# A change to a kernel

A Trainium2 kernel in raw Bass. Each change is traced through the code before it is run; then its result is given, and at the end why.

## The inputs

From the reference program:

~~~python
D_MODEL = 1024
BATCH = 1
SEQ = 256
DEPTH = 2
DEC_BATCH = 8
DEC_SEQ = 1
PAST_LEN = 1024
PAGE_SIZE = 128
CONV_W = D_MODEL // 4
CONV_K = 31
POOL_W = D_MODEL // 4
POOL_WINDOWS = (2, 4, 8, 16)
POOL_GROUPS = len(POOL_WINDOWS)
POOL_GW = POOL_W // POOL_GROUPS
POOL_BUF = max(POOL_WINDOWS) - 1
HEAD_DIM = 64
ATTN_W = D_MODEL - CONV_W - POOL_W
N_HEADS = ATTN_W // HEAD_DIM
N_KV_HEADS = 2
IDX_HEADS = 4
IDX_DIM = 64
INDEX_TOPK = 256
ROPE_THETA = 500000.0
ROPE_FRAC = 4
Q_BLOCK = 128
D_FF = 2816
D_MIX = CONV_W + POOL_W + ATTN_W
NORM_EPS = 1e-6
IN_SPLITS = (2 * CONV_W, POOL_W, ATTN_W, N_KV_HEADS * HEAD_DIM, N_KV_HEADS * HEAD_DIM,
             IDX_HEADS * IDX_DIM, IDX_DIM, IDX_HEADS)
D_IN = sum(IN_SPLITS)
kernel_name = 'hymba_conv_pool_dsa_decoder_step'
~~~

The reference program's inputs, by name, type and shape:

~~~text
x_prompt: float32 [1, 256, 1024]
x_sample: float32 [8, 1, 1024]
cache_k: float32 [2, 80, 128, 2, 64]
cache_v: float32 [2, 80, 128, 2, 64]
cache_kidx: float32 [2, 80, 128, 64]
state_conv: float32 [2, 8, 30, 256]
state_pool: float32 [2, 8, 15, 256]
page_table: int32 [8, 8]
ffn1_norm_pre: float32 [2, 1024]
ffn1_w_gate: float32 [2, 1024, 2816]
ffn1_w_up: float32 [2, 1024, 2816]
ffn1_w_down: float32 [2, 2816, 1024]
ffn1_norm_post: float32 [2, 1024]
mix_norm_pre: float32 [2, 1024]
w_in: float32 [2, 1024, 1860]
conv_dw: float32 [2, 31, 256]
conv_dw_bias: float32 [2, 256]
conv_ln_gain: float32 [2, 256]
conv_ln_bias: float32 [2, 256]
conv_pw: float32 [2, 256, 256]
pool_w: float32 [2, 4, 64, 64]
pool_scale: float32 [2, 256]
w_out: float32 [2, 1024, 1024]
mix_norm_post: float32 [2, 1024]
ffn2_norm_pre: float32 [2, 1024]
ffn2_w_gate: float32 [2, 1024, 2816]
ffn2_w_up: float32 [2, 1024, 2816]
ffn2_w_down: float32 [2, 2816, 1024]
ffn2_norm_post: float32 [2, 1024]
~~~

## The kernel

This version passes the check below. Parts that the changes do not touch are left out, as marked.

~~~python
from contextlib import ExitStack
import numpy as np
import concourse.bass as bass
from concourse import mybir
F32, F32R, I32 = mybir.dt.float32, mybir.dt.float32r, mybir.dt.int32
AL = mybir.AluOpType
ACT = mybir.ActivationFunctionType
AX = mybir.AxisListType
D, DFF, DEPTH = 1024, 2816, 2
NP, NB = 256, 8
NT = NP + NB
KD, KF = D // 128, DFF // 128
HD, NH, IH = 64, 8, 4
PAGE, NPG = 128, 8
# ... lines 15 to 19 left out
U_FFN = 3 * KF
N_IN, N_OUT = 16, 8
U_MIX = U_FFN
U_FFN2 = U_MIX + N_IN + N_OUT
# ... lines 24 to 29 stand in the diff
NPAR = PSC + 2
C_ID, C_PERM, C_DUP, C_DUPP, C_SWAP, C_ONE = (128 * i for i in range(6))
C_COS = 768
C_SIN = C_COS + NT
# ... lines 34 to 40 left out
SHIFTS = (27, 23, 19, 15, 11, 7, 3, 0)
NS = PAST + 1
ORDER = (0, 1, 7, 2, 3, 4, 5, 6)
WARM = 9
BIG = 1e30
TAKEN = -2e38
SIGNALS = dict(
# ... lines 48 to 54 stand in the diff
    s_p=4, s_masked=4, p_exp=4, p_norm=4, p_t=8, p_tc=8, o_p=4, o_hi=4, o_lo=4,
    s_s=1, s_smax=1, p_sexp=1, p_snorm=1, p_st=1, p_stc=1, k_used=8, v_used=2, o_sc=1, o_st=1, o_ms=1,
    o_shi=1, o_slo=1, dg=1,
    tanh=2, glu=2, stack=1, diag=2, conv=1, c_part=4, c_fold=1, conv_p=1, c_sum=1, c_cent=1, c_sq=1, c_var=1, c_rms=1, c_norm=1, c_silu=1,
# ... lines 59 to 62 left out
FIRST = dict(y_new=8, w_hi=3, w_lo=3, x_hi=8, x_lo=8, sq_pre=8, mm_pre=8, rms_pre=1, rstd=1,
             unit_done=1, gs=1, us=1, mid=1, h_lo=1)
def build(nc, xT, wts, par, cst, ptab, digits, kT, vC, kxT, scT, spT,
          yT, okT, ovT, okiT, ocP, ocS, opP, opS):
    ctx = ExitStack()
    with ctx:
        at = [nc.sbuf_base + 64 - nc.sbuf_base % 64]
        def place(name, shape, dt, where=at):
            n = 4 * int(np.prod(shape[1:]))
            t = nc.alloc_sbuf_tensor_at(name, shape, dt, offset=where[0])
            where[0] += -(-n // 32) * 32
            assert where[0] <= nc.sbuf_usable_end, (name, where[0])
            return t
        raw = place("raw", [128, RAW, 1024], F32)
        w_hi = place("w_hi", [128, SPLIT, 1024], F32R)
        w_lo = place("w_lo", [128, SPLIT, 1024], F32R)
        h = place("h", [128, KD, NT], F32)
        x_hi = place("x_hi", [128, KD, NT], F32R)
        y_at, vx_at = [at[0]], [at[0] - 4 * KD * NT]
        x_lo = place("x_lo", [128, KD, NT], F32R)
        y = place("y", [128, KD, NT], F32, y_at)
        vx = place("vx", [128, NB - KV, PAST], F32, vx_at)
        assert vx_at[0] <= at[0]
# ... lines 86 to 91 stand in the diff
        s_sq = [at[0]]
        sq = place("sq", [128, KD, NT], F32)
        s_gs0, s_gs = at[0], [at[0]]
        gs = place("gs", [128, 3, NT], F32)
        us = place("us", [128, 3, NT], F32)
        gs_end = at[0]
        rstd_post = place("rstd_post", [128, NT], F32)
        rstd = place("rstd", [128, NT], F32)
        junk = place("junk", [128, 8], F32)
        pars = place("pars", [128, NPAR], F32)
# ... lines 102 to 104 left out
        s_kx = [at[0]]
        s_dg = [at[0]]
        kx = place("kx", [128, 4, PAST], F32)
        kx_end = at[0]
# ... lines 109 to 112 left out
        LA = place("LA", [128, 2 * 136], F32)
        LQ = place("LQ", [128, 4, 32], F32)
        gp = place("gp", [128, 2, 30 + NP], F32)
        pp = place("pp", [128, 2, PB + NP], F32)
# ... lines 117 to 122 stand in the diff
        ak = place("ak", [128, NT], F32, s1)
        av = place("av", [128, NT], F32, s1)
        X = place("X", [128, NS], F32, s1)
        crs = place("crs", [128, NT], F32, s1)
# ... lines 127 to 174 left out
        PS = ctx.enter_context(nc.psum_tensor("PS", [128, 8, 512], F32))
        sem = {n: ctx.enter_context(nc.semaphore(n)) for n in SIGNALS}
        raw_full = [ctx.enter_context(nc.semaphore(f"raw_full{i}")) for i in range(RAW)]
# ... lines 178 to 191 left out
        def at_layer(L, name, k):
            return L * SIGNALS[name] + (k + FIRST.get(name, 0))
        ffn_loop = (KF - 1) // 3
# ... lines 195 to 201 stand in the diff
                    wts[bass.ds(i * RAW + n, 1)].rearrange("a p n -> p (a n)")
                sp.dma_start(raw[:, n % RAW, :], src).then_inc(raw_full[n % RAW], 16)
            def page(n):
                return sp.value_load(tab[0:1, n:n + 1] if isinstance(n, int) else tab[0:1, bass.ds(n, 1)], min_val=0, max_val=kT.shape[1] - 1)
            def cache(src, L, q, g, at):
                sp.dma_start(kv[:, q, bass.ds(g * PAGE, PAGE)] if not isinstance(g, int) else
                             kv[:, q, g * PAGE:g * PAGE + PAGE],
                             src[L, bass.ds(at, 1)].rearrange("b p n -> (b p) n")) \
                    .then_inc(kv_full[q], 16)
            def batch(src, L, q, places, name, k):
                sp.wait_ge(sem[name], at_layer(L, name, k))
                for g in range(NPG):
                    cache(src, L, q, g, places[g])
            def first_values(L, q, places):
                for g in range(NPG):
                    sp.dma_start(vx[:, q, g * PAGE:g * PAGE + PAGE],
                                 vC[L, bass.ds(places[2 * q][g], 1)].rearrange("b p n -> (b p) n")).then_inc(vx_full, 16)
            sp.dma_start(pars[:, :], par[0]).then_inc(inputs, 16)
            sp.dma_start(h[:, :, :], xT).then_inc(inputs, 16)
            sp.dma_start(con[:, C_ONE:C_COS], cst[:, C_ONE:C_COS]).then_inc(inputs, 16)
            for n in range(4):
                unit(n)
            sp.dma_start(con[:, 0:C_ONE], cst[:, 0:C_ONE]).then_inc(tables, 16)
            sp.dma_start(con[:, C_COS:C_WXM], cst[:, C_COS:C_WXM]).then_inc(tables, 16)
            sp.dma_start(tab[:, :], ptab).then_inc(tables, 16)
            for n in range(4, RAW):
                unit(n)
            sp.wait_ge(tables, 48)
            for L in range(DEPTH):
                n = L * UNITS + RAW
# ... lines 232 to 235 left out
                with sp.Fori(0, NPG) as g:
                    for j in range(RAW):
                        unit(n + j, g)
                    for b in range(NB):
                        half = slice(64 * (b % 2), 64 * (b % 2) + 64)
                        sp.dma_start(kx[half, b // 2, bass.ds(g * PAGE, PAGE)],
                                     kxT[L, bass.ds(page(g + b * NPG), 1)].rearrange("b p n -> (b p) n")) \
                            .then_inc(kx_full, 16)
                n += NPG * RAW
                with sp.Fori(0, NPG // 2) as i:
                    for j in range(RAW):
                        unit(n + j, i)
# ... lines 248 to 250 left out
                n += NPG // 2 * RAW
                end = L * UNITS + U_MIX + 21
                for n in range(n, end):
                    unit(n)
                    if n >= end - 6:
                        read((1, 3, 5, 7, 0, 2)[n - end + 6])
                sp.wait_ge(sem["unit_done"], at_layer(L, "unit_done", U_MIX + N_IN - 1))
# ... lines 258 to 263 left out
                for n in range(end, L * UNITS + U_FFN2):
                    unit(n)
                n = L * UNITS + U_FFN2
                last = (L + 1) * UNITS + (RAW if L + 1 < DEPTH else TAIL)
                with sp.Fori(0, (last - n) // RAW) as i:
                    for j in range(RAW):
                        unit(n + j, i)
                for n in range(last - (last - n) % RAW, last):
                    unit(n)
            for i, d in enumerate(ORDER):
                sp.wait_ge(sem["h_new"], at_layer(DEPTH - 1, "h_new", SIGNALS["h_new"] - KD + i + 1))
                sp.dma_start(yT[:, d, :], h[:, d, :]).then_inc(result, 16)
            sp.wait_ge(result, KD * 16)
# ... lines 277 to 290 stand in the diff
                for i, d in enumerate(ORDER):
                    act.wait_ge(sem["h_new"], at_layer(L, "h_new", k0 + i + 1))
                    act.activation(x_hi[:, d, :], h[:, d, :], ACT.Copy,
                                   scale=pars[:, gain + d:gain + d + 1]).then_inc(sem["x_hi"], 1)
                    act.activation(sq[:, d, :], h[:, d, :], ACT.Square).then_inc(sem["sq_pre"], 1)
                split(L, u)
                act.wait_ge(sem["mm_pre"], at_layer(L, "mm_pre", k0 + KD))
                act.activation(rstd[:, :], PS[:, 7, 0:NT], ACT.Sqrt,
                               scale=1.0 / D, bias=epsb[:, 0:1]).then_inc(sem["rms_pre"], 1)
            def post(L, n, nxt):
                for d in range(KD):
                    if n == 1:
                        act.wait_ge(sem["unit_done"], at_layer(L, "unit_done", U_MIX + N_IN + d + 1))
                    elif d < KD - 1:
                        act.wait_ge(sem["y_done"], at_layer(L, "y_done", 7 * (n // 2) + d + 1))
                    else:
                        act.wait_ge(sem["unit_done"], at_layer(L, "unit_done", U_FFN if n == 0 else UNITS))
                    if d == 0:
                        act.activation(y[:, 0, :], PS[:, 0, 0:NT], ACT.Copy).then_inc(sem["y_out"], 1)
                    act.activation(sq[:, d, :], PS[:, d, 0:NT], ACT.Square).then_inc(sem["sq_post"], 1)
                split(L, (U_FFN, U_FFN2, UNITS)[n] + 1)
                act.wait_ge(sem["mm_post"], at_layer(L, "mm_post", n + 1))
                four, at = (1, 0) if n == 1 else (4, 1)
                act.activation(rstd_post[:, :], PS[:, 0, 0:NT], ACT.Sqrt,
                               scale=four / D, bias=epsb[:, at:at + 1]).then_inc(sem["rms_post"], 1)
                pre(L, 8 * n, nxt, (U_FFN, U_FFN2, UNITS)[n] + 2)
                warm(1 + n, ACT.Tanh if n == 0 else ACT.Silu)
            def ffn(L, u0, f0):
# ... lines 319 to 321 left out
                def hi(f, k, i=0):
                    act.wait_ge(sem["mid"], at_layer(L, "mid", i * 3 + (f0 + f + 1)))
                    out = h_hi[:, k, :] if isinstance(k, int) else h_hi[:, bass.ds(k, 1), :]
                    act.activation(out, us[:, f % 3, :], ACT.Copy).then_inc(sem["h_hi"], 1)
# ... lines 326 to 341 left out
            def mixer(L):
                u0 = U_MIX
                def tanh(c):
                    act.wait_ge(sem["chunk"], at_layer(L, "chunk", 5 + 2 * c))
# ... lines 346 to 350 left out
                for n, (bank, out) in enumerate(((4, relu[:, 0:2, :]), (5, relu[:, 2:4, :]),
# ... lines 352 to 355 left out
                        ACT.Relu, scale=SCALE).then_inc(sem["idx_relu"], 1)
                split(L, u0 + 8)
                tanh(1)
# ... lines 359 to 374 stand in the diff
                    act.activation(pp[:, c, PB:], xp[:, c, 0:NP], ACT.Copy)
                    ins = act.activation(stp[:, c, :, PB], xp[:, c, NP:], ACT.Copy)
                ins.then_inc(sem["pool_c"], 1)
                act.wait_ge(sem["conv"], at_layer(L, "conv", 1))
                for i, bank in enumerate(CONV_BANKS):
                    act.activation(cpart[:, i, :], PS[:, bank, :], ACT.Copy).then_inc(sem["c_part"], 1)
                act.wait_ge(sem["c_fold"], at_layer(L, "c_fold", 1))
                for c in range(2):
                    ins = act.activation(cacc[:, c, 0:NP], PS[:, 7, NP * c:NP * c + NP], ACT.Identity,
                                         bias=pars[:, DWB + c:DWB + c + 1])
                ins.then_inc(sem["conv_p"], 1)
                def exps(j):
                    act.wait_ge(sem["s_masked"], at_layer(L, "s_masked", j + 1))
                    for a in range(2):
                        for b, (lo, hi) in enumerate(((0, 256), (256, 384))):
# ... lines 390 to 395 left out
                for j in range(4):
                    if j < 3:
                        exps(j + 1)
                    for a in range(2):
# ... lines 400 to 402 left out
                        act.activation(pT[:, a, :], PS[:, (7, 0)[a], 0:384], ACT.Copy).then_inc(sem["p_tc"], 1)
                    act.wait_ge(sem["o_p"], at_layer(L, "o_p", j + 1))
                    act.activation(h_hi[:, 4 + j, 0:NP], PS[:, 1, 0:NP], ACT.Copy).then_inc(sem["o_hi"], 1)
# ... lines 406 to 413 left out
                act.activation(pTs[:, :, :].rearrange("p c (q r) -> p c q r", q=4),
                               PS[:, 6:8, :].rearrange("p a b -> p (a b)").rearrange(
                                   "p (c q x) -> p c q x", c=NPG, q=4)[:, :, :, 0:16], ACT.Copy).then_inc(sem["p_stc"], 1)
                act.wait_ge(sem["c_norm"], at_layer(L, "c_norm", 1))
                for c in range(2):
                    ins = act.activation(cacc[:, c, :], cacc[:, c, :], ACT.Silu,
                                         scale=pars[:, LNG + c:LNG + c + 1], bias=pars[:, LNB + c:LNB + c + 1])
                ins.then_inc(sem["c_silu"], 1)
                act.wait_ge(sem["c_silu"], at_layer(L, "c_silu", 1))
                act.activation(cp_hi[:, :, :], cacc[:, :, :], ACT.Copy).then_inc(sem["c_hi"], 1)
                act.wait_ge(sem["pool_y"], at_layer(L, "pool_y", 1))
                act.activation(pl_hi[:, :, :], pw[:, :, :], ACT.Copy).then_inc(sem["pl_hi"], 1)
                act.wait_ge(sem["c_out"], at_layer(L, "c_out", 1))
                act.activation(h_hi[:, 0:2, :], PS[:, 4:6, 0:NT], ACT.Copy).then_inc(sem["c_ohi"], 1)
                act.wait_ge(sem["unit_done"], at_layer(L, "unit_done", u0 + N_IN))
                for c in range(2):
                    ins = act.activation(h_hi[:, 2 + c, :], PS[:, 6 + c, 0:NT], ACT.Copy,
                                         scale=pars[:, PSC + c:PSC + c + 1])
                ins.then_inc(sem["pl_ohi"], 1)
                act.wait_ge(sem["v_used"], at_layer(L, "v_used", 2))
                for q in range(4):
                    ins = act.activation(osb[32 * q:32 * q + 8, :, :], PS[32 * q:32 * q + 8, 2:4, 0:128], ACT.Copy)
# ... lines 436 to 438 left out
                act.activation(h_hi[:, 4:8, NP:], ms[:, :, :], ACT.Copy).then_inc(sem["o_shi"], 1)
# ... lines 440 to 444 left out
            for u in range(TAIL):
                act.wait_ge(raw_full[u], 16)
                act.activation(w_hi[:, u, :], raw[:, u, :], ACT.Copy).then_inc(sem["w_hi"], 1)
            for d in ORDER:
                act.activation(x_hi[:, d, :], h[:, d, :], ACT.Copy,
                               scale=pars[:, PRE1 + d:PRE1 + d + 1]).then_inc(sem["x_hi"], 1)
                act.activation(sq[:, d, :], h[:, d, :], ACT.Square).then_inc(sem["sq_pre"], 1)
            act.wait_ge(sem["mm_pre"], KD)
            act.activation(rstd[:, :], PS[:, 7, 0:NT], ACT.Sqrt, scale=1.0 / D,
                           bias=epsb[:, 0:1]).then_inc(sem["rms_pre"], 1)
            with act.Fori(0, DEPTH) as L:
                ffn(L, 0, 0)
                post(L, 0, PREM)
# ... lines 458 to 462 left out
        def _(dve):
            tt, ts, stt = dve.tensor_tensor, dve.tensor_scalar, dve.scalar_tensor_tensor
            def split(L, u, i=0):
                raw_ready(dve, L, u, i)
# ... lines 467 to 473 stand in the diff
                stt(x_lo[:, d, :], h[:, d, :], pars[:, gain + d:gain + d + 1],
                    x_hi[:, d, :].bitcast(F32), AL.mult, AL.subtract).then_inc(sem["x_lo"], 1)
            steps = [0]
# ... lines 477 to 482 left out
            def post(L, n, gain, nxt):
                for d in range(0, KD, 2):
                    dve.wait_ge(sem["sq_post"], at_layer(L, "sq_post", 8 * n + d + 2))
                    tt(sq[:, d, :], sq[:, d, :], sq[:, d + 1, :], AL.add).then_inc(sem["y_sum"], 1)
                split(L, (U_FFN, U_FFN2, UNITS)[n] + 1)
                dve.wait_ge(sem["rms_post"], at_layer(L, "rms_post", n + 1))
                after(L, step(L, dve.reciprocal(rstd_post[:, :], rstd_post[:, :])))
                for i in range(KD + 2):
                    if i < KD:
                        d = ORDER[i]
                        stt(y[:, d, :], PS[:, d, 0:NT] if d else y[:, d, :], pars[:, gain + d:gain + d + 1],
                            rstd_post[:, :], AL.mult, AL.mult).then_inc(sem["y_new"], 1)
                    if i > 1:
                        pre_lo(L, 8 * n, i - 2, nxt)
                split(L, (U_FFN, U_FFN2, UNITS)[n] + 2)
                dve.wait_ge(sem["rms_pre"], at_layer(L, "rms_pre", n + 1))
                dve.reciprocal(rstd[:, :], rstd[:, :]).then_inc(sem["rstd"], 1)
            def ffn(L, n, u0, f0):
                def gate(f, i=0):
                    dve.wait_ge(sem["unit_done"], at_layer(L, "unit_done", i * RAW + (u0 + 2 * f + 1)))
                    if not isinstance(i, int):
                        dve.wait_ge(sem["mid"], at_layer(L, "mid", i * 3 + (f0 + max(f - 2, 0))))
                    tt(gs[:, f % 3, :], PS[:, 2 * (f % 3), 0:NT], rstd[:, :], AL.mult).then_inc(sem["gs"], 1)
                def up(f, i=0):
                    dve.wait_ge(sem["unit_done"], at_layer(L, "unit_done", i * RAW + (u0 + 2 * f + 2)))
                    dve.wait_ge(sem["h_lo"], at_layer(L, "h_lo", i * 3 + (f0 + max(f - 2, 0))))
                    tt(us[:, f % 3, :], PS[:, 2 * (f % 3) + 1, 0:NT], rstd[:, :], AL.mult).then_inc(sem["us"], 1)
                def lo(f, k, i=0):
                    dve.wait_ge(sem["h_hi"], at_layer(L, "h_hi", i * 3 + (f0 + f + 1)))
                    if isinstance(k, int):
# ... lines 513 to 515 left out
                    tt(out, us[:, f % 3, :], hi.bitcast(F32), AL.subtract).then_inc(sem["h_lo"], 1)
                dve.wait_ge(sem["rstd"], at_layer(L, "rstd", n))
# ... lines 518 to 534 left out
            def mixer(L):
                u0 = U_MIX
                perms, ropes = [0], [0]
                def chunk(m, *outs):
                    dve.wait_ge(sem["unit_done"], at_layer(L, "unit_done", u0 + m + 1))
                    for n, (out, src, by) in enumerate(outs):
                        ins = stt(out, src, by[0], by[1], AL.mult, AL.mult)
                    ins.then_inc(sem["chunk"], 1)
# ... lines 543 to 556 left out
                def glu(c):
# ... lines 558 to 561 left out
                    stt(stc[:, c, :, CK - 1], cg[:, c, NP:], 1.0, cv[:, c, NP:], AL.add, AL.mult).then_inc(sem["glu"], 1)
# ... lines 563 to 584 left out
                def signs(counted):
                    after(L, counted)
                    linked(ts(reach, cnt, float(TOPK_S), None, AL.is_ge))
                    ts(rank, reach, float(2 * TOPK_S - NS - 1), float(NS - TOPK_S + 1), AL.mult, AL.add)
                    linked(ts(sign, reach, 2.0, -1.0, AL.mult, AL.add))
                    linked(ts(Z[:, :], X[:, :], sign, None, AL.mult))
# ... lines 591 to 595 left out
                def digit(i):
                    dve.wait_ge(sem["digit"], at_layer(L, "digit", i + 1))
                    unit = 2.0 ** SHIFTS[i]
                    linked(ts(found, PS[:, 6, 448 + i:449 + i], unit if SHIFTS[i] else 0.5, -unit, AL.mult, AL.add))
# ... lines 600 to 608 left out
                dve.wait_ge(sem["rstd"], at_layer(L, "rstd", 1))
# ... lines 610 to 622 left out
                tt(w4[:, :, 0:16].rearrange("p m (a e) -> p m a e", a=2)[:, :, :, 0:IH],
                    kiw[:, NP:].rearrange("p (m a) -> p m a", a=2).unsqueeze(3).to_broadcast([128, 4, 2, IH]),
                    con[:, C_WIM:C_WIM + 32].rearrange("p (m a b) -> p m a b", m=4, a=2), AL.mult).then_inc(sem["wi_mask"], 1)
# ... lines 626 to 628 left out
                stt(wx[:, :], PS[:, 2, 0:128], IH ** -0.5, con[:, C_OWN:C_OWN + 128], AL.mult, AL.mult)
# ... lines 630 to 643 left out
                split(L, u0 + 8)
                plain(6, cg[:, 1, :])
                add_heads(wk1, relu, C_CA1, 0)
                add_heads(wk0, relu0, C_CA0, 1)
# ... lines 648 to 654 stand in the diff
                          pars[:, DW:DW + 2 * CK].rearrange("p (a b) -> p a b", a=2).unsqueeze(2).to_broadcast(
                              [128, 2, NB, CK]), AL.mult))
                linked(dve.tensor_reduce(cacc[:, :, NP:], ctmp[:, :, :, :], AX.X, AL.add))
# ... lines 658 to 684 stand in the diff
                count(4)
                split(L, u0 + 15)
                digit(4)
                count(5)
                for c in range(2):
                    dve.wait_ge(sem["unit_done"], at_layer(L, "unit_done", u0 + 13 + c + 1))
                    p = PS[:, (13 + c) % 2, 0:NT]
                    tt(xp[:, c, :], p, rstd[:, :], AL.mult).then_inc(sem["chunk"], 1)
# ... lines 693 to 716 left out
                a = step(L, ts(bias1[:, :], wk1[:, :], TAKEN / 2, -BIG, AL.is_gt, AL.mult))
                b = step(L, ts(bias0[:, :], wk0[:, :], TAKEN / 2, -BIG, AL.is_gt, AL.mult))
# ... lines 719 to 722 left out
                def masked(j):
# ... lines 724 to 727 left out
                    linked(tt(s, PS[:, 2:4, 0:384], bias[:, :].unsqueeze(1).to_broadcast([128, 2, 384]), AL.add))
# ... lines 729 to 731 left out
                    ts(spm[:, j % 2, :], spm[:, j % 2, :], -SCALE, None, AL.mult).then_inc(sem["s_masked"], 1)
                def norm(j):
                    dve.wait_ge(sem["p_exp"], at_layer(L, "p_exp", j + 1))
                    after(L, step(L, dve.reciprocal(sps[:, j % 2, :], sps[:, j % 2, :])))
                    for b, (lo, hi) in enumerate(((0, 256), (256, 384))):
                        t = sp_[:, j % 2, :, lo:hi]
                        ins = tt(t, t, sps[:, j % 2, b:4:2].unsqueeze(2).to_broadcast([128, 2, hi - lo]), AL.mult)
                    ins.then_inc(sem["p_norm"], 1)
                def above():
                    digit(7)
                    linked(tt(thr, prefix.bitcast(F32), sign, AL.mult))
# ... lines 743 to 751 left out
                def heads_out(j):
                    dve.wait_ge(sem["o_hi"], at_layer(L, "o_hi", j + 1))
                    tt(h_lo[:, 4 + j, 0:NP], PS[:, 1, 0:NP],
                        h_hi[:, 4 + j, 0:NP].bitcast(F32), AL.subtract).then_inc(sem["o_lo"], 1)
# ... lines 756 to 780 left out
                ts(smx[:, 1:2], smx[:, 0:1], -SCALE, None, AL.mult).then_inc(sem["s_smax"], 1)
                dve.wait_ge(sem["p_sexp"], at_layer(L, "p_sexp", 1))
                after(L, step(L, dve.reciprocal(smx[:, 3:4], smx[:, 2:3])))
                ts(psm[:, :], psm[:, :], smx[:, 3:4], None, AL.mult).then_inc(sem["p_snorm"], 1)
                dve.wait_ge(sem["p_snorm"], at_layer(L, "p_snorm", 1))
                ts(heads(dg[:, :]), own_rows, psm[:, PAST:], None, AL.mult).then_inc(sem["dg"], 1)
# ... lines 787 to 792 left out
                tt(cp_lo[:, :, :], cacc[:, :, :], cp_hi[:, :, :].bitcast(F32), AL.subtract).then_inc(sem["c_lo"], 1)
                dve.wait_ge(sem["pl_hi"], at_layer(L, "pl_hi", 1))
                tt(pl_lo[:, :, :], pw[:, :, :], pl_hi[:, :, :].bitcast(F32), AL.subtract).then_inc(sem["pl_lo"], 1)
                dve.wait_ge(sem["c_ohi"], at_layer(L, "c_ohi", 1))
                tt(h_lo[:, 0:2, :], PS[:, 4:6, 0:NT], h_hi[:, 0:2, :].bitcast(F32), AL.subtract).then_inc(sem["c_olo"], 1)
# ... lines 798 to 814 left out
                tt(h_lo[:, 4:8, NP:], ms[:, :, :], h_hi[:, 4:8, NP:].bitcast(F32), AL.subtract).then_inc(sem["o_slo"], 1)
# ... lines 816 to 818 left out
            dve.memset(LA[:, :], 0.0).then_inc(sem["unit_done"], 1)
# ... lines 820 to 824 left out
            dve.sem_inc(sem["y_new"], FIRST["y_new"])
            dve.wait_ge(inputs, 48)
            for u in range(TAIL):
                dve.wait_ge(raw_full[u], 16)
                dve.wait_ge(sem["w_hi"], u + 1)
                tt(w_lo[:, u, :], raw[:, u, :], w_hi[:, u, :].bitcast(F32), AL.subtract).then_inc(sem["w_lo"], 1)
            for i, d in enumerate(ORDER):
                dve.wait_ge(sem["x_hi"], i + 1)
                stt(x_lo[:, d, :], h[:, d, :], pars[:, PRE1 + d:PRE1 + d + 1],
                    x_hi[:, d, :].bitcast(F32), AL.mult, AL.subtract).then_inc(sem["x_lo"], 1)
            dve.wait_ge(sem["rms_pre"], 1)
            dve.reciprocal(rstd[:, :], rstd[:, :]).then_inc(sem["rstd"], 1)
# ... lines 837 to 850 left out
        def _(pe):
# ... lines 852 to 855 left out
            def split_ready(L, u, i=0):
                pe.wait_ge(sem["w_lo"], L * UNITS + i * RAW + (u + 1))
            def col(k):
                return slice(128 * k, 128 * k + 128)
# ... lines 860 to 875 left out
            def pre_sum(L, n, i):
                if i == 0:
                    pe.wait_ge(sem["y_new"], at_layer(L, "y_new", 8 * n + 3))
                pe.wait_ge(sem["sq_pre"], at_layer(L, "sq_pre", 8 * n + i + 1))
                pe.matmul(PS[:, 7, 0:NT], ones, sq[:, ORDER[i], :],
                          start=(i == 0), stop=(i == KD - 1)).then_inc(sem["mm_pre"], 1)
            def first_units(L, n, u0):
                split_ready(L, u0 + 1)
                for i, d in enumerate(ORDER):
                    pre_sum(L, n, i)
                    pe.wait_ge(sem["x_hi"], at_layer(L, "x_hi", 8 * n + i + 1))
                    for part in range(2):
                        w = (u0 + part) % SPLIT
                        pe.matmul(PS[:, part, 0:NT], w_hi[:, w, col(d)], x_hi[:, d, :], start=(i == 0), stop=False)
                        pe.matmul(PS[:, part, 0:NT], w_lo[:, w, col(d)], x_hi[:, d, :], start=False, stop=False)
                    pe.wait_ge(sem["x_lo"], at_layer(L, "x_lo", 8 * n + i + 1))
                    for part in range(2):
                        ins = pe.matmul(PS[:, part, 0:NT], w_hi[:, (u0 + part) % SPLIT, col(d)], x_lo[:, d, :],
                                        start=False, stop=(i == KD - 1))
                        if i == KD - 1:
                            ins.then_inc(sem["unit_done"], 1)
            def ffn(L, n, u0, f0):
                def gate_up(f, i=0):
                    for part in range(2):
# ... lines 900 to 902 left out
                        ins = rows_by_k(PS[:, 2 * (f % 3) + part, 0:NT], u, x_hi, x_lo)
                        ins.then_inc(sem["unit_done"], 1)
                def down(k, at_k, i=0, order=range(KD), before={}, start=False, stop=False):
# ... lines 906 to 908 left out
                    hi, lo = (t[:, at_k, :] if isinstance(at_k, int) else t[:, bass.ds(at_k, 1), :]
                              for t in (h_hi, h_lo))
                    for d in order:
                        if d in before:
                            pe.wait_ge(sem["us"], at_layer(L, "us", before[d]))
                        ins = three(PS[:, d, 0:NT], u % SPLIT, col(d), hi, lo, start, stop)
                        if stop and d < KD - 1:
                            ins.then_inc(sem["y_done"], 1)
                    ins.then_inc(sem["unit_done"], 1)
# ... lines 918 to 928 left out
            def mixer(L):
                u0 = U_MIX
                def unit(m, each=None):
                    split_ready(L, u0 + m)
# ... lines 933 to 938 stand in the diff
                def digit(i):
                    pe.wait_ge(sem["count"], at_layer(L, "count", i + 1))
                    pe.matmul(PS[:, 6, 448 + i:449 + i], con[:, C_OWN:C_OWN + 128], rad[:, 1:2],
                              start=True, stop=True).then_inc(sem["digit"], 1)
                def taps(first, rounds):
                    for r in range(first, first + rounds):
                        for c in range(2):
                            for j in range(4):
                                k = 4 * r + j
                                for i, bank in enumerate(CONV_BANKS):
# ... lines 949 to 954 left out
                    if first + rounds == 8:
# ... lines 956 to 964 left out
                unit(2)
                perm(0, qi[:, 0, :], 2).then_inc(sem["perm"], 1)
                perm(1, qi[:, 1, :], 3).then_inc(sem["perm"], 1)
                unit(3)
# ... lines 969 to 973 left out
                unit(4)
# ... lines 975 to 982 left out
                unit(5)
                pe.wait_ge(sem["rope"], at_layer(L, "rope", 3))
                pe.wait_ge(sem["wi_w"], at_layer(L, "wi_w", 1))
                for blk, (q0, n) in enumerate(((128, 256), (0, 128))):
# ... lines 987 to 992 left out
                unit(6)
# ... lines 994 to 1004 left out
                unit(7)
                pe.wait_ge(sem["idx_dr"], at_layer(L, "idx_dr", 1))
                for c in range(2):
                    pe.matmul(PS[:, 4 + c, :], wx[:, :], rd[:, 512 * c:512 * c + 512], start=True, stop=True)
# ... lines 1009 to 1015 stand in the diff
                pe.wait_ge(sem["chunk"], at_layer(L, "chunk", 9))
                pe.wait_ge(sem["idx_x"], at_layer(L, "idx_x", 1))
                for b in range(2):
                    ins = pe.transpose(PS[:, 6, 128 + 128 * b:256 + 128 * b], av[:, 128 * b:128 * b + 128], ident)
# ... lines 1020 to 1042 stand in the diff
                digit(6)
                taps(5, 3)
                digit(7)
                fold()
# ... lines 1047 to 1073 left out
                for j in range(4):
                    pe.wait_ge(sem["p_norm"], at_layer(L, "p_norm", j + 1))
                    for a in range(2):
                        if j:
                            pe.wait_ge(sem["p_tc"], at_layer(L, "p_tc", 2 * j - 1 + a))
                        elif a == 0:
                            pe.wait_ge(sem["conv_p"], at_layer(L, "conv_p", 1))
                        else:
                            pe.wait_ge(sem["chunk"], at_layer(L, "chunk", 15))
                        p = sp_[:, j % 2, a, :]
                        for n, c in enumerate((256, 0, 128)):
# ... lines 1085 to 1121 left out
                def values(s):
# ... lines 1123 to 1129 left out
                    for c in range(NPG):
                        for q in range(KV):
                            at = 16 * q + 8 * s
# ... lines 1133 to 1147 left out
                ins.then_inc(sem["unit_done"], 1)
# ... lines 1149 to 1165 left out
                half_out(0, False).then_inc(sem["unit_done"], 1)
                half_out(1, False).then_inc(sem["unit_done"], 1)
                for o in range(2, KD):
                    split_ready(L, u0 + N_IN + o)
                    ins = rows_by_k(PS[:, o, 0:NT], u0 + N_IN + o, h_hi, h_lo)
                    ins.then_inc(sem["unit_done"], 1)
# ... lines 1172 to 1179 left out
            for i, d in enumerate(ORDER):
                if i == 0:
                    pe.wait_ge(sem["y_new"], at_layer(DEPTH, "y_new", 3 - KD))
                pe.wait_ge(sem["sq_pre"], DEPTH * SIGNALS["sq_pre"] + i + 1)
                pe.matmul(PS[:, 7, 0:NT], ones, sq[:, d, :],
                          start=(i == 0), stop=(i == KD - 1)).then_inc(sem["mm_pre"], 1)
        @block.gpsimd
        def _(pool):
# ... lines 1188 to 1192 left out
            def ffn(L, f0):
                def mid(f, i=0):
                    pool.wait_ge(sem["silu"], at_layer(L, "silu", i * 3 + (f0 + f + 1)))
                    pool.wait_ge(sem["us"], at_layer(L, "us", i * 3 + (f0 + f + 1)))
                    pool.tensor_tensor(us[:, f % 3, :], gs[:, f % 3, :], us[:, f % 3, :], AL.mult).then_inc(sem["mid"], 1)
# ... lines 1198 to 1201 left out
            def add(L, n):
                for i, d in enumerate(ORDER):
                    pool.wait_ge(sem["y_new"], at_layer(L, "y_new", 8 * n + i + 1))
                    pool.tensor_tensor(h[:, d, :], h[:, d, :], y[:, d, :], AL.add).then_inc(sem["h_new"], 1)
            replica = digits.rearrange("(u x q s) k -> u q s x k", u=2, x=8, q=4)
            owner = cst[0:NB, C_OWN:C_OWN + 128].rearrange("(q s) n -> q s n", s=2)
            for q in range(4):
                for u in range(2):
                    rows = slice(32 * q + 16 * u, 32 * q + 16 * u + 16)
                    pool.dma_start(radi[rows, 0:len(SHIFTS)], replica[u, q]).then_inc(layout, 16)
                    pool.dma_start(Z[rows, 0:128],
                                   owner[q].unsqueeze(1).to_broadcast([2, 8, 128])).then_inc(layout, 16)
            pool.wait_ge(setup, 1)
            with pool.Fori(0, DEPTH) as L:
                pool.dma_start(stc[:, :, :, 0:CK - 1], scT[bass.ds(L, 1)].rearrange("a p c b k -> p (a c) b k")) \
                    .then_inc(state_full, 16)
                pool.dma_start(stp[:, :, :, 0:PB], spT[bass.ds(L, 1)].rearrange("a p c b k -> p (a c) b k")) \
# ... lines 1219 to 1224 stand in the diff
                pool.dma_start(ocP[bass.ds(L, 1)].rearrange("a p c k -> p (a c) k"), gp[:, :, NP:]).then_inc(stored, 16)
                pool.dma_start(out4(ocS), stc[:, :, :, 1:]).then_inc(stored, 16)
                pool.wait_ge(tables, 48)
                pool.wait_ge(sem["stack"], at_layer(L, "stack", 1))
                pool.wait_ge(sem["idx_d"], at_layer(L, "idx_d", 1))
                for c in range(2):
                    pool.tensor_tensor(dgw[:, c, :, :],
                                       stack[:, :].unsqueeze(1).to_broadcast([128, CK, 32]),
                                       pars[:, DW + CK * c:DW + CK * c + CK].unsqueeze(2).to_broadcast([128, CK, 32]),
                                       AL.mult).then_inc(sem["diag"], 1)
# ... lines 1235 to 1237 left out
                pool.wait_ge(sem["unit_done"], at_layer(L, "unit_done", U_MIX + N_IN - 1))
                pool.dma_start(out(okiT), ki[0:64, :]).then_inc(stored, 16)
                with pool.Fori(0, NPG) as g:
                    for q in (2, 3):
                        at = pool.value_load(tab[0:1, bass.ds(g + 2 * q * NPG, 1)], min_val=0, max_val=kT.shape[1] - 1)
                        pool.dma_start(vx[:, q, bass.ds(g * PAGE, PAGE)],
                                       vC[bass.ds(L, 1), bass.ds(at, 1)].rearrange("a b p n -> (a b p) n")) \
# ... lines 1245 to 1257 left out
                pstep(L, pool.tensor_tensor(pw[:, :, :], pw[:, :, :],
                                            con[:, C_CNT:C_CNT + 2 * NT].rearrange("p (a b) -> p a b", a=2), AL.mult))
                pool.tensor_tensor(pw[:, :, :], pw[:, :, :], xp[:, :, :], AL.subtract).then_inc(sem["pool_y"], 1)
# ... lines 1261 to 1264 left out
                pool.wait_ge(sem["x_lo"], at_layer(L, "x_lo", 24))
                pool.dma_start(pars[:, :], par[bass.ds(L + 1, 1)].rearrange("a p n -> (a p) n")).then_inc(pars_full, 16)
# ... lines 1267 to 1271 left out
def _constants():
# ... lines 1273 to 1276 left out
    for first in (C_PERM, C_DUPP):
        for row in range(128):
            if rot[row] < 16:
                src, sign = (row + 8, -1) if rot[row] < 8 else (row - 8, 1)
                c[src if first == C_PERM else src % 64, first + row] = sign
# ... lines 1282 to 1308 left out
def kernel(**inputs):
# ... lines 1310 to 1321 left out
    for layer in range(DEPTH):
        u = layer * UNITS
        for n, first in (("ffn1", u), ("ffn2", u + U_FFN2)):
# ... lines 1325 to 1335 left out
        for g in range(4):
            at = 64 * (g % 2)
            misc[at:at + 64, 512 + 128 * (g // 2) + at:512 + 128 * (g // 2) + at + 64] = a["pool_w"][layer, g]
        wts[u + U_MIX + N_IN:u + U_FFN2] = _units(a["w_out"][layer][mixed])
    col = lambda v: v.reshape(-1, 128).T
# ... lines 1341 to 1380 left out
~~~

## The check

Each version is built for the chip and then run in the instruction-level simulator with its race detector on. The run must end, and the outputs must be finite and agree with the reference within bounds. A version can fail by a data race, a semaphore race, a deadlock, NaN or inf, wrong values, a read of memory that it has not written, or a refusal by the build. The simulator fills memory that was never written with NaN and refuses most reads of bytes that still belong to an earlier tile.

## Change 1, to the kernel above

~~~diff
--- before.py
+++ after.py
@@ -24,6 +24,7 @@
 UNITS = U_FFN2 + U_FFN
 RAW, SPLIT, KV = 6, 3, 4
 TAIL = 3
+DIRECT = range(U_MIX + 9, U_MIX + 15)
 PRE1, POST1, PREM, POSTM, PRE2, POST2, PRE1N = (8 * i for i in range(7))
 DW = 56
 DWB, LNG, LNB, PSC = DW + 2 * CK, DW + 2 * CK + 2, DW + 2 * CK + 4, DW + 2 * CK + 6
@@ -48,7 +49,7 @@
     w_hi=UNITS, w_lo=UNITS, unit_done=UNITS,
     gs=2 * KF, silu=2 * KF, us=2 * KF, mid=2 * KF, h_hi=2 * KF, h_lo=2 * KF,
     y_done=14, y_out=3, sq_post=24, y_sum=12, mm_post=3, rms_post=3, y_new=24, h_new=24,
-    x_hi=24, x_lo=24, sq_pre=24, mm_pre=24, rms_pre=3, rstd=3,
+    x_all=8, x_hi=24, x_lo=24, sq_pre=24, mm_pre=24, rms_pre=3, rstd=3,
     chunk=15, perm=8, rope=8, wi_t=1, wi_mask=1, wi_x=1, wi_w=1, swap=1, lq=1,
     idx_p=4, idx_relu=4, v_t=1, v_nat=1, count=8, digit=8, conv_s=1, idx_d=1, idx_dr=1, idx_s=1, idx_x=1, pool_c=1,
     mask_p=1, mask_s=1, la=1,
@@ -86,6 +87,7 @@
         s1 = [at[0] + 4 * KD * NT]
         h_hi = place("h_hi", [128, KF, NT], F32R)
         s1_end = at[0]
+        s_whole = [at[0]]
         s2 = [at[0] + 4 * KD * NT]
         h_lo = place("h_lo", [128, KF, NT], F32R)
         s2_end = at[0]
@@ -117,6 +119,7 @@
         osb = place("osb", [128, 2, 128], F32)
         stc = place("stc", [128, 2, NB, CK], F32)
         stp = place("stp", [128, 2, NB, PB + 1], F32)
+        x_all = place("x_all", [128, KD, NT], F32, s_whole)
         qi = place("qi", [128, 2, NT], F32, s1)
         ki = place("ki", [128, NT], F32, s1)
         aq = place("aq", [128, 4, NT], F32, s1)
@@ -195,7 +198,9 @@
         @block.sync
         def _(sp):
             def unit(n, i=0):
-                if not isinstance(i, int) or n >= RAW:
+                if n % UNITS - RAW in DIRECT:
+                    sp.wait_ge(sem["unit_done"], FIRST["unit_done"] + n - RAW + 1)
+                elif not isinstance(i, int) or n >= RAW:
                     sp.wait_ge(sem["w_hi"], i * RAW + (n - RAW + 1))
                     sp.wait_ge(sem["w_lo"], i * RAW + (n - RAW + 1))
                 src = wts[n] if isinstance(i, int) else \
@@ -277,14 +282,15 @@
         def raw_ready(e, L, u, i=0):
             e.wait_ge(raw_full[u % RAW], L * (16 * UNITS // RAW) + i * 16 + 16 * (u // RAW + 1))
         def split_free(e, L, u, i=0):
-            e.wait_ge(sem["unit_done"], at_layer(L, "unit_done", i * RAW + (u - SPLIT + 1)))
+            back = SPLIT + (len(DIRECT) if u in range(DIRECT.stop, DIRECT.stop + SPLIT) else 0)
+            e.wait_ge(sem["unit_done"], at_layer(L, "unit_done", i * RAW + (u - back + 1)))
         @block.scalar
         def _(act):
-            def split(L, u, i=0, first=False):
+            def split(L, u, i=0):
                 raw_ready(act, L, u, i)
-                if not first:
-                    split_free(act, L, u, i)
-                act.activation(w_hi[:, u % SPLIT, :], raw[:, u % RAW, :], ACT.Copy).then_inc(sem["w_hi"], 1)
+                split_free(act, L, u, i)
+                act.activation(w_hi[:, u % SPLIT, :], raw[:, u % RAW, :], ACT.Copy) \
+                    .then_inc(sem["w_hi"], 1 + (len(DIRECT) if u == DIRECT.stop else 0))
             def warm(i, func):
                 act.activation(junk[:, i:i + 1], epsb[:, 0:1], func)
             def pre(L, k0, gain, u):
@@ -359,16 +365,13 @@
                 act.wait_ge(sem["idx_d"], at_layer(L, "idx_d", 1))
                 act.activation(rd[:, 0:PAST], PS[:, 4:6, :].rearrange("p a b -> p (a b)"), ACT.Relu, scale=SCALE)
                 act.activation(rd[:, PAST:], PS[:, 6, 0:1], ACT.Relu, scale=SCALE).then_inc(sem["idx_dr"], 1)
-                split(L, u0 + 9)
                 act.wait_ge(sem["idx_s"], at_layer(L, "idx_s", 1))
                 act.activation(X[:, 0:PAST], PS[:, 4:6, :].rearrange("p a b -> p (a b)"), ACT.Copy)
                 act.activation(X[:, PAST:], PS[:, 6, 0:1], ACT.Copy).then_inc(sem["idx_x"], 1)
-                split(L, u0 + 10)
-                split(L, u0 + 11)
                 act.wait_ge(sem["v_t"], at_layer(L, "v_t", 1))
                 act.activation(vn[:, :, :], PS[:, 6, 128:384].rearrange(
                     "p (a b) -> p a b", a=2), ACT.Copy).then_inc(sem["v_nat"], 1)
-                for m in range(12, 18):
+                for m in range(15, 18):
                     split(L, u0 + m)
                 act.wait_ge(sem["chunk"], at_layer(L, "chunk", 15))
                 for c in range(2):
@@ -467,7 +470,8 @@
                 split_free(dve, L, u, i)
                 dve.wait_ge(sem["w_hi"], L * UNITS + i * RAW + (u + 1))
                 tt(w_lo[:, u % SPLIT, :], raw[:, u % RAW, :],
-                    w_hi[:, u % SPLIT, :].bitcast(F32), AL.subtract).then_inc(sem["w_lo"], 1)
+                    w_hi[:, u % SPLIT, :].bitcast(F32), AL.subtract) \
+                    .then_inc(sem["w_lo"], 1 + (len(DIRECT) if u == DIRECT.stop else 0))
             def pre_lo(L, k, i, gain):
                 d = ORDER[i]
                 dve.wait_ge(sem["x_hi"], at_layer(L, "x_hi", k + i + 1))
@@ -648,7 +652,6 @@
                 glu(1)
                 for _ in range(3):
                     top8()
-                split(L, u0 + 9)
                 plain(7, ak[:, :])
                 top8()
                 linked(tt(ctmp[:, :, :, :], stc[:, :, :, :],
@@ -658,27 +661,22 @@
                 for c in range(2):
                     ins = ts(cacc[:, c, NP:], cacc[:, c, NP:], pars[:, DWB + c:DWB + c + 1], None, AL.add)
                 ins.then_inc(sem["conv_s"], 1)
-                split(L, u0 + 10)
                 plain(8, av[:, :])
                 counted_ = count_above_zero()
                 rope(ak[:, :], 2)
                 signs(counted_)
                 count(0)
-                split(L, u0 + 11)
                 plain(9, aq[:, 0, :])
                 digit(0)
                 count(1)
-                split(L, u0 + 12)
                 plain(10, aq[:, 1, :])
                 rope(aq[:, 0, :], 2)
                 digit(1)
                 count(2)
-                split(L, u0 + 13)
                 plain(11, aq[:, 2, :])
                 rope(aq[:, 1, :], 2)
                 digit(2)
                 count(3)
-                split(L, u0 + 14)
                 plain(12, aq[:, 3, :])
                 rope(aq[:, 2, :], 2)
                 digit(3)
@@ -933,6 +931,14 @@
                     if m > 2:
                         pe.wait_ge(sem["chunk"], at_layer(L, "chunk", m - 1))
                     rows_by_k(PS[:, 6 if m == 2 else m % 2, 0:NT], u0 + m, x_hi, x_lo, each).then_inc(sem["unit_done"], 1)
+                def whole(m):
+                    raw_ready(pe, L, u0 + m)
+                    pe.wait_ge(sem["x_all"], at_layer(L, "x_all", KD))
+                    pe.wait_ge(sem["chunk"], at_layer(L, "chunk", m - 1))
+                    for k in range(KD):
+                        ins = pe.matmul(PS[:, m % 2, 0:NT], raw[:, (u0 + m) % RAW, col(k)], x_all[:, k, :],
+                                        start=(k == 0), stop=(k == KD - 1))
+                    ins.then_inc(sem["unit_done"], 1)
                 def perm(m, x, bank, which=C_PERM):
                     pe.wait_ge(sem["chunk"], at_layer(L, "chunk", m + 1))
                     return pe.matmul(PS[:, bank, 0:NT], con[:, which:which + 128], x, start=True, stop=True)
@@ -1009,7 +1015,7 @@
                 pe.matmul(PS[:, 6, 0:1], wx[:, :], rd[:, PAST:], start=True, stop=True).then_inc(sem["idx_s"], 1)
                 unit(8)
                 perm(7, ak[:, :], 2).then_inc(sem["perm"], 1)
-                unit(9)
+                whole(9)
                 pe.wait_ge(sem["glu"], at_layer(L, "glu", 2))
                 pe.wait_ge(sem["diag"], at_layer(L, "diag", 2))
                 pe.wait_ge(sem["idx_relu"], at_layer(L, "idx_relu", 4))
@@ -1020,23 +1026,23 @@
                 ins.then_inc(sem["v_t"], 1)
                 pe.wait_ge(sem["v_nat"], at_layer(L, "v_nat", 1))
                 digit(0)
-                unit(10)
+                whole(10)
                 pe.wait_ge(sem["rope"], at_layer(L, "rope", 4))
                 perm(9, aq[:, 0, :], 2).then_inc(sem["perm"], 1)
                 digit(1)
-                unit(11)
+                whole(11)
                 pe.wait_ge(sem["rope"], at_layer(L, "rope", 5))
                 perm(10, aq[:, 1, :], 2).then_inc(sem["perm"], 1)
                 digit(2)
-                unit(12)
+                whole(12)
                 pe.wait_ge(sem["rope"], at_layer(L, "rope", 6))
                 perm(11, aq[:, 2, :], 2).then_inc(sem["perm"], 1)
                 digit(3)
-                unit(13)
+                whole(13)
                 pe.wait_ge(sem["rope"], at_layer(L, "rope", 7))
                 perm(12, aq[:, 3, :], 2).then_inc(sem["perm"], 1)
                 digit(4)
-                unit(14)
+                whole(14)
                 taps(0, 2)
                 digit(5)
                 taps(2, 3)
@@ -1219,6 +1225,9 @@
                     .then_inc(state_full, 16)
                 ffn(L, 0)
                 add(L, 0)
+                for d in ORDER:
+                    pool.tensor_scalar(x_all[:, d, :], h[:, d, :], pars[:, PREM + d:PREM + d + 1], None,
+                                       AL.mult).then_inc(sem["x_all"], 1)
                 out = lambda t: t[bass.ds(L, 1)].rearrange("a p n -> (a p) n")
                 out4 = lambda t: t[bass.ds(L, 1)].rearrange("a p c b k -> p (a c) b k")
                 pool.wait_ge(sem["glu"], at_layer(L, "glu", 2))
~~~

### Trace

1. The hunks, in order.
 - DIRECT: 6 units, U_MIX+9 to U_MIX+14.
 - SIGNALS: new semaphore `x_all=8`.
 - `s_whole`: an address pointer taken after `h_hi`.
 - `x_all`: [128, 8, NT] F32 placed at `s_whole`.
 - SP `unit`: the wait before reloading a slot whose old unit is in DIRECT becomes `unit_done`.
 - `split_free`, ACT and DVE `split`: a longer step back for three units; an increment of 7 on unit DIRECT.stop; the `first` argument removed.
 - ACT and DVE mixer: splits 9 to 14 removed.
 - PE: `whole(m)` reads `raw` and `x_all` in F32 and writes PS bank m%2; it replaces `unit` for 9 to 14.
 - Pool: eight `tensor_scalar` from `h` and `pars` into `x_all` after `add(L, 0)`.

2. Numbers. KF=22, U_FFN=U_MIX=66, U_FFN2=90, UNITS=156, NT=264. DIRECT is 75..80 and DIRECT.stop is 81. 156 divides by 6 and by 3, so slots keep their phase across layers.

3. SP waits. `n % UNITS - RAW in DIRECT` holds for n%156 = 81..86. The printed advances are 6+48+24=78, and the static loop runs to `end`=87, so 81..86 fall there with integer n. Fori bases 6..11, 54..59 and 90..95 give 0..5, 48..53 and 84..89, never in DIRECT; the highest Fori unit before 78 is 77, which maps to 71. The tail 312..314 gives negatives. For n=81 the wait is 1+81-6+1=77. Unit u done leaves `unit_done` at u+2, so 77 means unit 75 done, the last reader of slot 3. At L=1, n=237 waits 233 = 156+77. This closes.

4. Counts of `w_hi` and `w_lo`. After unit 74 they stand at 75; unit 81 adds 7, giving 82, as `u + 1` requires. DVE waits 82 for unit 81, and SP n=87 waits 82. The values 76 to 81 belong to units no longer split; PE `split_ready` for them went with `unit(9)`..`unit(14)`. Nothing printed waits on a value inside the jump expecting a partial meaning.

5. `split_free`. Units 81, 82, 83 step back 9, to 72, 73, 74, the same slots 0, 1, 2. For 81 the target is k=73, which is unit 72 done. Unit 84 steps back 3, to 81. Both ACT and DVE use the same function, so the split buffers close. No visible call passes `first`.

6. Can the new waits form a cycle? Raw loads 75..80 need only splits 69..74. `whole(9)` needs that load, `x_all` and chunk 8. SP n=81 then needs unit 75, and ACT's split 15 needs load 81. PE reaches `whole(10)` after `v_nat`, which ACT posts before `for m in range(15, 18)`. DVE splits 15 only after `count(4)`, when units up to 13 have progressed. Unit 14 does not wait for split 15. No cycle appears; the body of `read` is left out.

7. `whole` operands. Raw weights and `x_all` are both F32, as `con` and the `perm` inputs are. Output is 264 fp32 columns within one 2 KiB bank, K order by `col(k)`, start on k=0, stop on k=7. `raw_ready(pe, L, 75)` waits L*416+208, the 13th load of slot 3. The chunk wait m-1 protects bank m%2 by waiting until the DVE has read the unit two back. TensorE matmuls complete in program order, so `unit_done` on the last one covers all reads of raw.

8. Storage. `x_all` covers 8448 bytes at the start of `h_lo`, that is `h_lo[:, 0:8, :]`. `s2` starts exactly after those 8448 bytes. Does FFN1 still read `h_lo` when Pool writes? Pool has waited `y_new`, which follows `sq_post`, whose last member follows `unit_done` U_FFN. So the reads are over. The mixer's `h_lo[:, 4 + j, 0:NP]` and `h_lo[:, 0:2, :]` writes come on DVE after it waited for unit 14 (`u0 + 13 + c + 1`, c=1). That closes the reuse.

9. Values. `x_hi` at this point is h times gain without `rstd`; `x_all` is h times `pars[:, PREM + d]`, and `plain` still applies the `rstd` factor later. Same product, better or equal precision. `pars` reaches Pool through `y_new`, since DVE read its post gain from `pars` earlier. The reload of `pars` waits `x_lo` 24, well after the mixer consumed `x_all`.

10. Who orders Pool's own read of `h`? The write is `pool.tensor_tensor(h[:, d, :], h[:, d, :], y[:, d, :], AL.add).then_inc(sem["h_new"], 1)`, and the read is `pool.tensor_scalar(x_all[:, d, :], h[:, d, :], ...`. Between the last add and the first `tensor_scalar` there is no `wait_ge`, neither on `h_new` nor through `pstep`.

11. Is there an indirect order? Adds wait `y_new` i+1. DVE issues `y_new` index i after `pre_lo` for index i-3, which waits `x_hi`, which ACT writes after `h_new` for that index. So Pool's wait for index 7 acquires completion of adds 0..4. Reads of d=0,1,7,2,3 are covered. Adds of index 5, 6, 7 (d = 4, 5, 6) are covered by nothing: their completion reaches only ACT and SP by `h_new`, and Pool takes no signal back before reading.

12. Does queue order suffice? The Trainium skill's GPSIMD page says completion gates what waits on the instruction's semaphore and does not hold back the next Pool instruction. It says cores are unordered against each other, while one core runs its own share in turn. Here reader and writer use the same partitions, so the stale-byte case it measured, a different core's partitions, does not arise on the chip. The detector, however, needs a recorded order. The kernel's other Pool chain of the very same shape, `pstep(L, pool.tensor_tensor(pw[...` followed by a `tensor_tensor` reading `pw` at equal partitions, goes through a step helper. ACT likewise waits `c_silu` on itself and DVE waits `p_snorm` on itself. The body of `pstep` is left out, so whether its wait is required cannot be proved, but the printed use points to same-engine dependences being tracked by semaphore.

13. Other reads of the new data: PE waits `x_all` at 8L+8, covering all eight writes. The following `add(L, 1)` overwrites `h` after a `y_new` that depends on the mixer units, hence on `x_all`. Both close.

14. Weighing. Slots, counts, storage, banks and values hold. The one open access is Pool's read of `h[:, 4]`, `h[:, 5]` and `h[:, 6]` after its own adds with no semaphore between. A detector that counts program order on Pool as enough would let the version through; one that demands a wait, as the `pstep` chain suggests, reports a read-after-write race in the first layer. The forecast is a data race on `h`, with a pass as the alternative.

Verdict before the run: it fails with a data race (chance of passing: 39 in 100).

### Result

The version failed with a data race.

~~~text
RaceCondition: Single-core race (core 0)
READ(h_52) without proper synchronization with prior op WRITE(h_52) which is Pool instruction #51, but this READ is only synchronized with Pool instructions through #50.
Prior Instruction I-8358 :  PL TensorTensor wait:S[y_new]>=R[Pool_tmp_8355] out=[dt.float32@h_52_set+1056:[[2112, 128], [1, 264]]] in=[dt.float32@h_52_set+1056:[[2112, 128], [1, 264]], dt.float32@y_55_set+1056:[[2112, 128], [1, 264]]] op=AluOpType.add  update:S[h_new]++1
Current Instruction I-8372 :  PL TensorScalarPtr out=[dt.float32@x_all_80_set+1056:[[2112, 128], [1, 264]]] in=[dt.float32@h_52_set+1056:[[2112, 128], [1, 264]], dt.float32@pars_65_set+20:[[126, 128], [1, 1]]] op0=AluOpType.mult reverse0=False op1=AluOpType.bypass reverse1=False apply_transpose=False is_tensor_scalar_addr=False is_scalar_tensor_tensor=False is_tensor_tensor_scan=False negate_second_output=False  update:S[x_all]++1
~~~

## Trying a fix

Step 11 found this fault. Offset 1056 is 4 * 264, so `h[:, 4, :]`, and `pars` +20 is `PREM + 4`. The write, I-8354's successor I-8358, is Pool #51, the add of index 5; reader I-8372 is covered only through #50.

~~~diff
--- before.py
+++ after.py
@@ -1226,4 +1226,5 @@
                 ffn(L, 0)
                 add(L, 0)
+                pool.wait_ge(sem["h_new"], at_layer(L, "h_new", KD))
                 for d in ORDER:
                     pool.tensor_scalar(x_all[:, d, :], h[:, d, :], pars[:, PREM + d:PREM + d + 1], None,
~~~

The eight adds of `add(L, 0)` bring `h_new` to 24L + 8, exactly the count of the new wait, so all of `h` is complete before the first `tensor_scalar`. The adds wait on nothing later, so no cycle arises, and `add(L, 1)` increments only after the wait. The remaining risk is a hidden fault in the storage shared with `h_lo`, the raw slots or left-out lines; the printed waits appear to close these. Chance of passing: 86 in 100.

The patched version passed the check.

The run confirms that the missing `h_new` order was the fault; the patched version was not run on a chip. The patch cures it with more order than needed: the read of position 0 also waits for the add of position 7. A wait on `h_new` for `i + 1` before the read of position `i` would order each read after its own add. "I-8354's successor I-8358" is unsupported: no message prints I-8354.

## Why change 1 failed

The rule comes from the message: program order on Pool does not count as synchronization, so a read of `h` needs a wait that reaches the completion of its own add.

Before the change, Pool's next read of `h` was in `add(L, 1)`. Its `y_new` waits follow mixer work that used all of `x_hi`, hence all eight adds.

For the chip, the Trainium skill's GPSIMD page measures stale bytes when a different core wrote them. Both operands here start at partition 0, so each core reads its own partitions; harm is unsettled.

The trace in hindsight. The forecast was right, and step 11 decided it: covered adds are 0 to 4, so position 5 is the first exposed read.

Step 12 left open whether the detector accepts Pool program order, since the body of `pstep` is not printed, and guessed from similar chains; the message settles that it does not. Step 6 leaves the body of `read` unseen. It also says that units up to 13 have progressed when the DVE passes `count(4)`. The printed order shows only units up to 12 done by then, because PE issues `digit(3)` before `whole(13)`. No cycle follows, since load 81 needs only unit 75, which is `whole(9)`. The patched version, which keeps every hunk, clears the doubts on semaphore counts, storage and deadlock, under the simulator only.

To carry over. When a new Pool instruction reads what an earlier Pool instruction wrote, look for a wait that reaches that write's completion, directly or by a chain of waits that leads back from it, or for an explicit drain. Work out how far such a chain reaches, since it may cover only the first few writes.
